# A change to a kernel

A Trainium2 kernel in Tile for eight cores. Each change is traced through the code before it is run; then its result is given, and at the end why.

## The reference

~~~python
import jax, jax.numpy as jnp
from jax import lax
import numpy as np
D_MODEL = 2048
BATCH = 1
SEQ = 256
DEPTH = 1
N_HEADS = 16
HEAD_DIM = 128
ATTN_WIDTH = N_HEADS * HEAD_DIM
MOBA_BLOCK = 256
MOBA_TOPK = 3
Q_CHUNK = 64
CONV_WIDTH = 1024
CONV_KERNEL = 31
D_FF = 5632
LN_EPS = 1e-5
DN_ALPHA = (2 * DEPTH) ** 0.25
DN_BETA = (8 * DEPTH) ** -0.25
IN_SPLITS = [ATTN_WIDTH, ATTN_WIDTH, ATTN_WIDTH, 2 * CONV_WIDTH, D_MODEL, D_MODEL]
IN_COLS = sum(IN_SPLITS)
kernel_name = "moba_conformer_gated_hybrid_deepnorm"
def alibi_slopes():
    return jnp.asarray(np.array([2.0 ** (-8.0 * (h + 1) / N_HEADS) for h in range(N_HEADS)], dtype=np.float32))
def layer_norm(x, g, b):
    xf = x.astype(jnp.float32)
    mu = jnp.mean(xf, -1, keepdims=True)
    var = jnp.mean(jnp.square(xf - mu), -1, keepdims=True)
    return ((xf - mu) * lax.rsqrt(var + LN_EPS)).astype(x.dtype) * g + b
def swiglu(x, wg, wu, wd):
    return (jax.nn.silu(x @ wg) * (x @ wu)) @ wd
def moba_attention(q, k, v):
    B, H, S, Dh = q.shape
    L = MOBA_BLOCK
    nb = -(-S // L)
    pad = ((0, 0), (0, 0), (0, nb * L - S), (0, 0))
    kp = jnp.pad(k, pad)
    vp = jnp.pad(v, pad)
    k_blk = kp.reshape(B, H, nb, L, Dh)
    v_blk = vp.reshape(B, H, nb, L, Dh)
    k_mean = jnp.mean(k_blk.astype(jnp.float32), axis=3)
    q_blk = jnp.arange(S) // L
    gate = jnp.einsum('bhsd,bhnd->bhsn', q.astype(jnp.float32), k_mean)
    past = jnp.arange(nb)[None, :] < q_blk[:, None]
    gate = jnp.where(past, gate, -jnp.inf)
    n_sel = min(MOBA_TOPK, nb)
    _, sel_idx = lax.top_k(gate, n_sel)
    sel_valid = jnp.arange(n_sel)[None, :] < q_blk[:, None]
    scale = HEAD_DIM ** -0.5
    slopes = alibi_slopes()
    sl4 = slopes.reshape(1, H, 1, 1)
    sl5 = slopes.reshape(1, H, 1, 1, 1)
    bi = jnp.arange(B)[:, None, None, None]
    hi = jnp.arange(H)[None, :, None, None]
    def chunk(c):
        t0 = c * Q_CHUNK
        t = t0 + jnp.arange(Q_CHUNK)
        q_c = lax.dynamic_slice_in_dim(q, t0, Q_CHUNK, axis=2)
        idx_c = lax.dynamic_slice_in_dim(sel_idx, t0, Q_CHUNK, axis=2)
        val_c = lax.dynamic_slice_in_dim(sel_valid, t0, Q_CHUNK, axis=0)
        k_sel = k_blk[bi, hi, idx_c]
        v_sel = v_blk[bi, hi, idx_c]
        s_sel = idx_c[..., None] * L + jnp.arange(L)
        sc_sel = jnp.einsum('bhqd,bhqnld->bhqnl', q_c, k_sel).astype(jnp.float32) * scale
        sc_sel = sc_sel - sl5 * (t[:, None, None] - s_sel).astype(jnp.float32)
        sc_sel = jnp.where(val_c[:, :, None], sc_sel, -jnp.inf)
        own0 = (t0 // L) * L
        k_own = lax.dynamic_slice_in_dim(kp, own0, L, axis=2)
        v_own = lax.dynamic_slice_in_dim(vp, own0, L, axis=2)
        s_own = own0 + jnp.arange(L)
        sc_own = jnp.einsum('bhqd,bhld->bhql', q_c, k_own).astype(jnp.float32) * scale
        sc_own = sc_own - sl4 * (t[:, None] - s_own[None, :]).astype(jnp.float32)
        sc_own = jnp.where(s_own[None, :] <= t[:, None], sc_own, -jnp.inf)
        scores = jnp.concatenate([sc_sel.reshape(B, H, Q_CHUNK, n_sel * L), sc_own], axis=-1)
        p = jax.nn.softmax(scores, axis=-1)
        p_sel = p[..., :n_sel * L].reshape(B, H, Q_CHUNK, n_sel, L).astype(v.dtype)
        p_own = p[..., n_sel * L:].astype(v.dtype)
        return (jnp.einsum('bhqnl,bhqnld->bhqd', p_sel, v_sel)
                + jnp.einsum('bhql,bhld->bhqd', p_own, v_own))
    outs = lax.map(chunk, jnp.arange(S // Q_CHUNK))
    return outs.transpose(1, 2, 0, 3, 4).reshape(B, H, S, Dh)
def conformer_conv(u, w_dw, b_dw, ln_g, ln_b, w_pw2):
    a, g = jnp.split(u, 2, axis=-1)
    h = a * jax.nn.sigmoid(g)
    h = lax.conv_general_dilated(h, w_dw, window_strides=(1,), padding=[(CONV_KERNEL - 1, 0)],
                                 dimension_numbers=('NWC', 'WIO', 'NWC'),
                                 feature_group_count=CONV_WIDTH) + b_dw
    h = jax.nn.silu(layer_norm(h, ln_g, ln_b))
    return h @ w_pw2
def token_mixer(h, w_in, conv_dw, conv_db, conv_ln_g, conv_ln_b, w_conv_out, w_attn_out, w_out):
    B, S, _ = h.shape
    z = h @ w_in
    q, k, v, u, ga, gc = jnp.split(z, list(np.cumsum(IN_SPLITS)[:-1]), axis=-1)
    to_heads = lambda t: t.reshape(B, S, N_HEADS, HEAD_DIM).transpose(0, 2, 1, 3)
    o = moba_attention(to_heads(q), to_heads(k), to_heads(v))
    y_attn = o.transpose(0, 2, 1, 3).reshape(B, S, ATTN_WIDTH) @ w_attn_out
    y_conv = conformer_conv(u, conv_dw, conv_db, conv_ln_g, conv_ln_b, w_conv_out)
    merged = jax.nn.sigmoid(ga) * y_attn + jax.nn.sigmoid(gc) * y_conv
    return merged @ w_out
def setup_float32(seed: int = 0) -> dict:
    key = jax.random.key(0)
    ks = jax.random.split(key, 24)
    f32 = jnp.float32
    nrm = lambda k, shape, s: jax.random.normal(k, shape, f32) * s
    gain = lambda k, n: 1.0 + nrm(k, (DEPTH, n), 0.02)
    bias = lambda k, n: nrm(k, (DEPTH, n), 0.02)
    return {
        "x": jax.random.normal(ks[0], (BATCH, SEQ, D_MODEL), f32),
        "ln1_g": gain(ks[1], D_MODEL), "ln1_b": bias(ks[2], D_MODEL),
        "ffn1_wg": nrm(ks[3], (DEPTH, D_MODEL, D_FF), D_MODEL ** -0.5),
        "ffn1_wu": nrm(ks[4], (DEPTH, D_MODEL, D_FF), D_MODEL ** -0.5),
        "ffn1_wd": nrm(ks[5], (DEPTH, D_FF, D_MODEL), DN_BETA * D_FF ** -0.5),
        "w_in": nrm(ks[6], (DEPTH, D_MODEL, IN_COLS), D_MODEL ** -0.5),
        "conv_dw": nrm(ks[7], (DEPTH, CONV_KERNEL, 1, CONV_WIDTH), CONV_KERNEL ** -0.5),
        "conv_db": bias(ks[8], CONV_WIDTH),
        "conv_ln_g": gain(ks[9], CONV_WIDTH), "conv_ln_b": bias(ks[10], CONV_WIDTH),
        "w_conv_out": nrm(ks[11], (DEPTH, CONV_WIDTH, D_MODEL), DN_BETA * CONV_WIDTH ** -0.5),
        "w_attn_out": nrm(ks[12], (DEPTH, ATTN_WIDTH, D_MODEL), DN_BETA * ATTN_WIDTH ** -0.5),
        "w_out": nrm(ks[13], (DEPTH, D_MODEL, D_MODEL), DN_BETA * D_MODEL ** -0.5),
        "ln2_g": gain(ks[14], D_MODEL), "ln2_b": bias(ks[15], D_MODEL),
        "ffn2_wg": nrm(ks[16], (DEPTH, D_MODEL, D_FF), D_MODEL ** -0.5),
        "ffn2_wu": nrm(ks[17], (DEPTH, D_MODEL, D_FF), D_MODEL ** -0.5),
        "ffn2_wd": nrm(ks[18], (DEPTH, D_FF, D_MODEL), DN_BETA * D_FF ** -0.5),
        "ln3_g": gain(ks[19], D_MODEL), "ln3_b": bias(ks[20], D_MODEL),
    }
def reference_float32(x, ln1_g, ln1_b, ffn1_wg, ffn1_wu, ffn1_wd, w_in, conv_dw, conv_db, conv_ln_g, conv_ln_b,
              w_conv_out, w_attn_out, w_out, ln2_g, ln2_b, ffn2_wg, ffn2_wu, ffn2_wd, ln3_g, ln3_b):
    h = x
    for l in range(DEPTH):
        h = layer_norm(DN_ALPHA * h + 0.5 * swiglu(h, ffn1_wg[l], ffn1_wu[l], ffn1_wd[l]), ln1_g[l], ln1_b[l])
        mix = token_mixer(h, w_in[l], conv_dw[l], conv_db[l], conv_ln_g[l], conv_ln_b[l],
                          w_conv_out[l], w_attn_out[l], w_out[l])
        h = layer_norm(DN_ALPHA * h + mix, ln2_g[l], ln2_b[l])
        h = layer_norm(DN_ALPHA * h + 0.5 * swiglu(h, ffn2_wg[l], ffn2_wu[l], ffn2_wd[l]), ln3_g[l], ln3_b[l])
    return h
_drawn_inputs = setup_float32
def setup_float32(seed=0):
    import zlib
    import numpy as np
    out = dict(_drawn_inputs(seed))
    spreads = {}
    factors = {'ln1_g': 2.681,
     'ln1_b': 2.69,
     'conv_db': 8.0,
     'conv_ln_g': 160.699,
     'conv_ln_b': 168.867,
     'ln2_g': 2.757,
     'ln2_b': 2.718,
     'ln3_g': 24.644,
     'ln3_b': 24.365}
    for name, (base, spread) in spreads.items():
        noise = np.random.default_rng([zlib.crc32(name.encode()), seed]).standard_normal(out[name].shape)
        drawn = base * np.exp(spread * noise) if base else spread * noise
        out[name] = __import__('jax').numpy.asarray(drawn.astype(out[name].dtype))
    for name, factor in factors.items():
        out[name] = (out[name] * factor).astype(out[name].dtype)
    return out
def setup_inputs():
    return {k: jnp.asarray(v).astype(jnp.bfloat16) for k, v in setup_float32(0).items()}
def reference(**inputs):
    out = reference_float32(**{k: v.astype(jnp.float32) for k, v in inputs.items()})
    return jax.tree.map(lambda v: v.astype(jnp.bfloat16), out)
~~~

## The kernel

This version passes the check below. Parts that the changes do not touch are left out, as marked.

~~~python
import numpy as np
import concourse.bass as bass
from concourse import mybir
BF = mybir.dt.bfloat16
F32 = mybir.dt.float32
I32 = mybir.dt.int32
ACT = mybir.ActivationFunctionType
OP = mybir.AluOpType
ALPHA = 2.0 ** 0.25
EPS = 1e-5
SCALE = 128.0 ** -0.5
NEG = -1e30
IN_FLIGHT = 1500000, 1100000
ET = mybir.EngineType
EIGHT = ("core_a", "core_b", "hbm")
def input_shard_spec():
    col3 = (None, None, EIGHT)
    row3 = (None, EIGHT, None)
    col2 = (None, EIGHT)
    return {
        "ffn1_wg": col3, "ffn1_wu": col3, "ffn1_wd": row3,
        "ffn2_wg": col3, "ffn2_wu": col3, "ffn2_wd": row3,
# ... lines 23 to 25 left out
    }
def play(steps, inserts=()):
    inserts = sorted(inserts, key=lambda t: t[0])
    n = 0
    for i, step in enumerate(steps):
        while n < len(inserts) and inserts[n][0] <= i:
            inserts[n][1]()
            n += 1
        step()
    for _, fn in inserts[n:]:
        fn()
class Kernel:
# ... lines 38 to 41 left out
    def sb(self, shape, dt, name, tag=None, bufs=None):
        kw = {}
        if tag:
            kw["tag"] = tag
        if bufs:
            kw["bufs"] = bufs
        return self.pool.tile(shape, dt, name=name, **kw)
    def bank(self, shape, dt=F32):
        self.count += 1
        return self.psum.tile(shape, dt, name=f"ps{self.count}", tag="bank", bufs=8)
    def mm(self, out, lhsT, rhs, start, stop, shared=True):
        self.nc.tensor.matmul(out, lhsT=lhsT, rhs=rhs, start=start, stop=stop, skip_group_check=shared)
    def load(self, out, in_, after=None):
        inst = self.nc.sync.dma_start(out=out, in_=in_)
        size = 2 * int(np.prod(out.shape))
        waits = [after] if after is not None else []
        total = size
        for old, n in reversed(self.loads):
            total += n
            if total > IN_FLIGHT[self.calm]:
                waits.append(old)
                break
        for w in waits:
            self.tc.add_manual_dep(inst.ins, w.name,
                                   mybir.DependencyInfo(mybir.DependencyClass.Sync, mybir.DependencyReason.DATA),
                                   reason="weight loads are paced")
        self.loads.append((inst.ins, size))
    def setup(self):
        nc, ins = self.nc, self.ins
        self.loads, self.calm = [], 0
        self.oxt = [self.sb([128, 2048], BF, f"ox{h}") for h in range(2)]
        self.ox = [t[:].rearrange("p (r m t) -> p r m t", m=2, t=128) for t in self.oxt]
        self.xin = self.sb([128, 16, 2, 128], BF, "xin", tag="w_q")
        self.load_first(0, 2)
        self.load_x(2, 4)
        nc.scalar.preload_act_table_set("exp_and_others")
        idf = self.sb([128, 128], F32, "idf")
        self.ident = self.sb([128, 128], BF, "ident")
        nc.gpsimd.memset(idf[:], 0.0)
        nc.gpsimd.affine_select(out=idf[:], in_=idf[:], compare_op=OP.not_equal, fill=1.0, base=0,
                                pattern=[[-1, 128]], channel_multiplier=1)
        self.idf = idf
        self.ones = self.sb([128, 128], BF, "ones")
        nc.vector.memset(self.ones[:], 1.0)
        self.srow = []
        for h in range(2):
            t = self.sb([128, 256], F32, f"srow{h}")
            nc.vector.memset(t[:], 0.0)
            self.srow.append(t)
        nc.vector.tensor_copy(self.ident[:], idf[:])
        self.load_small()
        self.avg = {}
        for d in (2048, 1024):
            self.avg[d] = self.sb([128, 128], F32, f"avg{d}")
            nc.gpsimd.memset(self.avg[d][:], 1.0 / d)
        self.taps = self.sb([128, 4, 8], F32, "taps")
        nc.gpsimd.memset(self.taps[:], 0.0)
        self.hs = self.sb([128, 4, 288], BF, "hs")
        nc.gpsimd.memset(self.hs[:], 0.0)
        s = self.sb
        self.rv = [s([128, 8, 256], BF, f"rv{h}") for h in range(2)]
        self.hx = [s([128, 8, 16, 16], BF, f"hx{h}") for h in range(2)]
        self.cx = [s([128, 8, 128], BF, f"cx{h}") for h in range(2)]
        self.shared = self.rv + self.hx + self.oxt + self.cx + self.srow
    def load_x(self, lo, hi):
        n = hi - lo
        view = self.xin[:].rearrange("p k h d -> p (k h d)")[:, lo * 256:hi * 256]
        self.nc.sync.dma_start(out=view.rearrange("p (h d) -> p h d", h=2),
                               in_=self.ins["x"][0].rearrange("(h p) d -> p h d", p=128)[:, :, lo * 128:hi * 128])
        self.xn.update({k: (view.rearrange("p (h d) -> p h d", h=2), k - lo) for k in range(lo, hi)})
    def load_first(self, lo, hi):
        if lo == 0:
            self.ga, self.ua, self.xn = [], [], {}
            self.load_x(0, 2)
        i, k = lo // 4, lo % 4
        if k == 0:
            self.ga.append(self.sb([128, 4, 768], BF, f"g1a{i}", tag=f"ga{i}"))
            self.ua.append(self.sb([128, 4, 384], BF, f"u1a{i}", tag=f"ua{i}"))
        ks = slice(k, k + hi - lo)
        self.load(self.ga[i][:, ks, 0:448], self.gu_src(1, "wg")[:, lo:hi, 0:448])
        self.load(self.ua[i][:, ks], self.gu_src(1, "wu")[:, lo:hi, 0:384])
    def load_small(self):
        nc, ins = self.nc, self.ins
        rows = self.sb([98, 128], BF, "rows")
        at = 0
        self.vec = {}
        for n, k in (("conv_dw", 31), ("ln1_g", 16), ("ln1_b", 16), ("ln2_g", 16), ("ln2_b", 16),
                     ("conv_db", 1), ("conv_ln_g", 1), ("conv_ln_b", 1)):
            src = ins[n][0, :, 0, :] if n == "conv_dw" else ins[n][0].rearrange("(k p) -> k p", p=128)
            nc.gpsimd.dma_start(out=rows[at:at + k, :], in_=src)
            self.vec[n] = at
            at += k
        self.rows = rows
        self.rows3 = self.sb([8, 2, 256], BF, "rows3")
        for i, n in enumerate(("ln3_g", "ln3_b")):
            nc.gpsimd.dma_start(out=self.rows3[:, i, :], in_=ins[n][0].rearrange("(c j) -> c j", j=256))
        slopes = np.array([[2.0 ** (-8.0 * (2 * r + h + 1) / 16) for h in range(2)] for r in range(8)], np.float32)
        tab = nc.inline_tensor(slopes, name="alibi_slopes")
        self.slope = self.sb([128, 2], F32, "slope")
        pid = nc.gpsimd.partition_id()
        nc.gpsimd.dma_start(out=self.slope[:], in_=tab[bass.ds(pid, 1), :].to_broadcast([128, 2]))
    def gu_src(self, which, n):
        return self.ins[f"ffn{which}_" + n][0].rearrange("(k p) n -> p k n", p=128)
    def load_gu_a(self, which, pieces, after=None):
        if 0 in pieces:
            self.ga, self.ua = [], []
        for i in pieces:
            self.ga.append(self.sb([128, 4, 768], BF, f"g{which}a{i}", tag=f"ga{i}"))
            self.ua.append(self.sb([128, 4, 384], BF, f"u{which}a{i}", tag=f"ua{i}"))
            for k in (0, 2):
                ks = slice(4 * i + k, 4 * i + k + 2)
                self.load(self.ga[i][:, k:k + 2, 0:448], self.gu_src(which, "wg")[:, ks, 0:448],
                          after if k == 0 else None)
                self.load(self.ua[i][:, k:k + 2], self.gu_src(which, "wu")[:, ks, 0:384])
    def load_gu_b(self, which, after=None):
        for i in range(4):
            self.load(self.ga[i][:, :, 448:768], self.gu_src(which, "wu")[:, 4 * i:4 * i + 4, 384:704],
                      after if i == 0 else None)
    def load_gu_c(self, which, after=None):
        self.gb = self.sb([128, 16, 256], BF, f"g{which}b", tag="gb")
        for j in range(4):
            ks = slice(4 * j, 4 * j + 4)
            self.load(self.gb[:, ks], self.gu_src(which, "wg")[:, ks, 448:704], after if j == 0 else None)
    def load_wd(self, which, after=None):
        src = self.ins[f"ffn{which}_wd"][0]
        self.wd = []
        self.wd5 = self.sb([128, 1024], BF, f"wd{which}_5", tag="wd5")
        for c in range(2):
            self.load(self.wd5[64 * c:64 * c + 64], src[384:448, 1024 * c:1024 * c + 1024], after if c == 0 else None)
        for i, lo in enumerate((0, 128, 256, 448, 576)):
            t = self.sb([128, 2048], BF, f"wd{which}_{i}", tag=f"wd{i}")
            for c in range(2):
                cols = slice(1024 * c, 1024 * c + 1024)
                self.load(t[:, cols], src[lo:lo + 128, cols])
            self.wd.append(t)
    def load_mixer(self, names):
        w = self.ins["w_in"][0].rearrange("(k p) n -> p k n", p=128)
        base = {"q": (0, 256), "k": (2048, 256), "v": (4096, 256), "a": (6144, 128), "g": (7168, 128),
                "ga": (8192, 256), "gc": (10240, 256)}
        for item in names:
            name, after = item if isinstance(item, tuple) else (item, None)
            n, j = name[:-1], int(name[-1])
            lo, cols = base[n]
            off = bass.ds(self.pid_sp * cols + lo, cols)
            if n not in self.w:
                if n in ("ga", "gc"):
                    self.w[n] = [self.sb([128, 8, cols], BF, f"w_{n}{i}", tag=f"wd{i + (2 if n == 'gc' else 0)}")[:]
                                 for i in range(2)]
                else:
                    t = self.sb([128, 16, cols], BF, f"w_{n}", tag=f"w_{n}")
                    self.w[n] = [t[:, 0:8], t[:, 8:16]]
# ... lines 193 to 195 left out
    def load_outs(self):
        for n, key, k, tag in (("ao", "w_attn_out", 16, "o0"), ("co", "w_conv_out", 8, "wd4")):
            t = self.sb([128, k, 256], BF, f"w_{n}", tag=tag)
            src = self.ins[key][0].rearrange("(k p) n -> p k n", p=128)
            for j in range(k // 4):
                self.load(t[:, 4 * j:4 * j + 4], src[:, 4 * j:4 * j + 4])
            self.w[n] = t
        self.wo = []
        src = self.ins["w_out"][0]
        wo = self.sb([128, 2, 2048], BF, "w_wo", tag="o2")
        for m in range(2):
            for c in range(2):
                cols = slice(1024 * c, 1024 * c + 1024)
                self.load(wo[:, m, cols], src[m * 128:(m + 1) * 128, cols])
            self.wo.append(wo[:, m])
    def warm(self, n):
        ps = self.bank([128, 128])
        for _ in range(n):
            self.mm(ps[:], self.ones[:], self.ones[:], True, True)
    def constants(self):
        nc, ins = self.nc, self.ins
        ps = self.bank([128, 128], BF)
# ... lines 218 to 244 left out
        for u in range(2):
            nc.vector.tensor_copy(self.place[:, u, 16 * u:16 * u + 16], self.sel[:])
    def ln3_vectors(self):
        nc = self.nc
        spread = self.sb([8, 8, 16], BF, "spread")
        nc.vector.tensor_copy(spread[:], self.ident[0:8, 0:8].unsqueeze(2).to_broadcast([8, 8, 16]))
        ps = self.bank([128, 2, 256])
        self.mm(ps[:].rearrange("p a j -> p (a j)"), spread[:].rearrange("q c t -> q (c t)"),
                self.rows3[:].rearrange("q a j -> q (a j)"), True, True)
        self.ln3 = self.sb([128, 2, 256], BF, "ln3")
        nc.scalar.copy(self.ln3[:], ps[:])
        self.lng3, self.lnb3 = self.ln3[:, 0, :], self.ln3[:, 1, :]
# ... lines 257 to 271 left out
    def c(self, name, k=1):
        at = self.vec[name]
        return self.col[:, at:at + k]
    def bcast(self, dst, src, pattern, **sizes):
        sem = self.sems.pop()
        inc = self.cc.remote_dma_broadcast_einops(dst, src, remote_sem=sem, repeat=pattern, sizes=sizes or None)
        self.cc.wait_inc(sem, inc, acquire=[dst])
    def rstd(self, key, ps, n, fill=lambda: None, between=()):
        nc = self.nc
        v, y, a = (self.sb([128, n], F32, f"v{i}_{key}", tag=f"v{i}_{n}", bufs=2)[:] for i in range(3))
        nc.scalar.activation(a, ps[:, 0:n], ACT.Square)
        fill()
        other = iter(between)
        step = lambda: next(other, lambda: None)()
        nc.vector.scalar_tensor_tensor(out=v, in0=ps[:, n:2 * n], scalar=EPS, in1=a, op0=OP.add, op1=OP.subtract)
        step()
        nc.vector.tensor_scalar(out=v, in0=v, scalar1=EPS, scalar2=None, op0=OP.max)
        step()
        nc.vector.tensor_scalar(out=y.bitcast(I32), in0=v.bitcast(I32), scalar1=-0.5, scalar2=1597463007.0,
                                op0=OP.mult, op1=OP.add)
        for _ in range(2):
            step()
            nc.vector.scalar_tensor_tensor(out=a, in0=y, scalar=-0.5, in1=y, op0=OP.mult, op1=OP.mult)
            step()
            nc.vector.tensor_tensor(out=a, in0=a, in1=v, op=OP.mult)
            step()
            nc.vector.scalar_tensor_tensor(out=y, in0=a, scalar=1.5, in1=y, op0=OP.add, op1=OP.mult)
        for fn in other:
            fn()
        return y
    def conv_stats(self, h, zz):
        nc = self.nc
        st = self.bank([128, 256])
        self.mm(st[:], self.ones[:], zz[:].rearrange("p a t -> p (a t)"), True, True)
        row = self.sb([1, 256], F32, f"row{h}", tag="row")
        nc.scalar.copy(row[:], st[0:1, :])
        self.bcast(self.srow[h][0:8, :], row[:], "R p f -> S (R p) f")
    def out_banks(self):
        return [(lo, n, self.bank([128, n, 128])) for lo, n in ((0, 4), (4, 4), (8, 4), (12, 2), (14, 2))]
    def rs_send(self, key, h, banks, natural=False):
        nc = self.nc
        src = self.sb([128, 2048], BF, f"rs_{key}{h}", tag="rs")
        sem = self.sems.pop()
        inc = 0
        sent = 0
        for b, (lo, n, ps) in enumerate(banks):
            if natural:
                out, in_ = src[:, lo * 128:(lo + n) * 128], ps[:].rearrange("p n t -> p (n t)")
            else:
                out = src[:].rearrange("p (r k t) -> p k r t", k=16, t=16)[:, lo:lo + n]
                in_ = ps[:].rearrange("p k (r t) -> p k r t", t=16)
            last = (nc.scalar.copy if b % 2 == 0 else nc.vector.tensor_copy)(out, in_)
            if natural and b in (1, 2, 4):
                done = lo + n
                inc += self.cc.remote_dma_broadcast_einops(
                    self.rv[h][:, sent // 2:done // 2].rearrange("p x j -> p (x j)"),
                    src[:, sent * 128:done * 128], remote_sem=sem,
                    rearrange="R (S t) n -> S (R t) n", sizes=dict(t=16))
                sent = done
        if not natural:
            inc = self.cc.remote_dma_broadcast_einops(self.rv[h][:], src[:].rearrange("p (r f) -> p r f", r=8),
                                                      remote_sem=sem, rearrange="R (x f) S n -> S (R f) x n",
                                                      sizes=dict(f=16))
        self.cc.wait_inc(sem, inc, acquire=[self.rv[h][:]])
        return last.ins
    def rs_sum(self, h, ps=None):
        onto = ps is not None
        if not onto:
            ps = self.bank([128, 256])
        for u in range(2):
            for b in range(4):
                self.mm(ps[32 * b:32 * b + 32, :], self.place[:, u, :], self.rv[h][:, 2 * b + u, :],
                        u == 0 and not onto, u == 1)
        return ps
    def ln_begin(self, key, h, resid, scale):
        nc = self.nc
        tot = self.rs_sum(h)
        z = self.sb([128, 256], F32, f"z_{key}{h}", tag="z", bufs=2)
        sq = self.sb([128, 256], F32, f"sq_{key}{h}", tag="sq")
        st = self.sb([128, 2, 16], F32, f"st_{key}{h}", tag="st", bufs=2)
        nc.vector.scalar_tensor_tensor(out=z[:], in0=tot[:], scalar=scale, in1=resid, op0=OP.mult, op1=OP.add)
        nc.scalar.activation(sq[:], z[:], ACT.Square)
        for n, t in enumerate((z, sq)):
            nc.vector.tensor_reduce(out=st[:, n, :], in_=t[:].rearrange("p (k t) -> p t k", t=16),
                                    axis=mybir.AxisListType.X, op=OP.add)
        return z, st
    def ln_end(self, key, h, z, st, parts=1, after_center=lambda: None, between=()):
        nc = self.nc
        ps = self.bank([128, 32])
        self.mm(ps[:], self.avg[2048][:], st[:].rearrange("p a t -> p (a t)"), True, True)
        z3 = z[:].rearrange("p (k t) -> p k t", t=16)
        ln = "ln1" if key == "n1" else "ln2"
        mu = self.sb([128, 16], F32, f"mu_{key}{h}", tag="mu16", bufs=2)
        def over_k(ap, n=16):
            return ap.unsqueeze(1).to_broadcast([128, n, 16])
        def over_t(name, lo=0, n=16):
            return self.c(name, 16)[:, lo:lo + n].unsqueeze(2).to_broadcast([128, n, 16])
        def center():
            nc.scalar.copy(mu[:], ps[:, 0:16])
            nc.gpsimd.tensor_tensor(out=z3, in0=z3, in1=over_k(mu[:]), op=OP.subtract)
            nc.gpsimd.tensor_tensor(out=z3, in0=z3, in1=over_t(ln + "_g"), op=OP.mult)
            after_center()
        rstd = self.rstd(f"{key}{h}", ps, 16, center, between=between)
        own = self.sb([128, 256], BF, f"own_{key}{h}")
        own3 = own[:].rearrange("p (k t) -> p k t", t=16)
        n = 16 // parts
        spans = [slice(lo, lo + n) for lo in range(0, 16, n)]
        for at in spans:
            nc.vector.tensor_tensor(out=z3[:, at], in0=z3[:, at], in1=over_k(rstd, n), op=OP.mult)
        for at in spans:
            self.ln_last = nc.vector.tensor_tensor(out=own3[:, at], in0=z3[:, at], in1=over_t(ln + "_b", at.start, n),
                                                   op=OP.add).ins
            self.bcast(self.hx[h][:, :, at, :].rearrange("p r k t -> p r (k t)"), own[:, at.start * 16:at.stop * 16],
                       "R p f -> S p R f")
        return own
    def gu_weights(self, s, i, k):
        j, k4 = k // 4, k % 4
        if i == 5:
            return self.ga[j][:, k4, 384:512]
        if i < 3:
            return (self.ua if s else self.ga)[j][:, k4, i * 128:(i + 1) * 128]
        if s:
            return self.ga[j][:, k4, 512 + (i - 3) * 128:512 + (i - 2) * 128]
        return self.gb[:, k, (i - 3) * 128:(i - 2) * 128]
    def gu_steps(self, i, rhs, ps):
        return [lambda s=s, k=k: self.mm(ps[:, s, :], self.gu_weights(s, i, k), rhs(k), k == 0, k == 15)
                for s in ((0, 1) if i < 3 else (1, 0) if i < 5 else (0,)) for k in range(16)]
    def act_fn(self, i, ps, n, out):
        nc = self.nc
        t = self.sb([128, 256], F32, "gt", tag="gt", bufs=2)
        p = 128 if i < 5 else 64
        nc.scalar.activation(t[0:p, 0:n], ps[0:p, 0, :], ACT.Tanh, scale=0.5)
        if i < 5:
            up = ps[:, 1, :]
        else:
            u = self.sb([64, 128], F32, "u5", tag="u5")
            nc.scalar.copy(u[:], ps[64:128, 0, :])
            up = u[:]
        nc.vector.scalar_tensor_tensor(out=t[0:p, 0:n], in0=t[0:p, 0:n], scalar=1.0, in1=ps[0:p, 0, :], op0=OP.add,
                                       op1=OP.mult)
        nc.vector.tensor_tensor(out=out[0:p], in0=t[0:p, 0:n], in1=up, op=OP.mult)
        if i == 5:
            nc.vector.tensor_tensor(out=out[64:128], in0=t[0:64, 0:n], in1=up, op=OP.mult)
    def down(self, h, natural, inserts=(), early=0):
        banks = self.out_banks()
        steps = []
        tok = slice(h * 128, (h + 1) * 128)
        def add(bank, lo, n, w, a, first, last):
            at, _, ps = bank
            if natural:
                steps.append(lambda: self.mm(ps[:, lo - at:lo - at + n].rearrange("p n t -> p (n t)"), a, w, first, last))
            else:
                for j in range(n):
                    steps.append(lambda j=j: self.mm(ps[:, lo - at + j, :], w[:, j * 128:(j + 1) * 128], a,
                                                     first and lo + j == at, last))
        pair = [(0, 4, 0), (8, 4, 2), (4, 4, 1), (12, 2, 3), (14, 2, 4)] if natural else \
               [(8 * c + n, 1, 2 * c + n // 4 + (n // 6 if c else 0)) for n in range(8) for c in range(2)]
        for lo, n, b in pair:
            c = lo // 8
            rows = slice(64 * c, 64 * c + 64)
            add(banks[b], lo, n, self.wd5[rows, (lo - 8 * c) * 128:(lo - 8 * c + n) * 128], self.act[5][rows, tok], True, False)
        order = [(b, i) for i in range(early) for b in banks]
        order += [(b, i) for b in banks for i in range(early, 5)]
        for b, i in order:
            lo, n, _ = b
            add(b, lo, n, self.wd[i][:, lo * 128:(lo + n) * 128], self.act[i][:, tok], False, i == 4)
        play(steps, inserts)
        return banks
    def proj_steps(self, n, h, ps, cols):
        w, hx = self.w[n], self.hx[h]
        return [lambda k=k, m=m: self.mm(ps[:, m, :], w[k // 8][:, k % 8, m * 128:(m + 1) * 128], hx[:, :, k, :], k == 0, k == 15)
                for m in range(cols // 128) for k in range(16)]
    def attn_scores(self, h):
        nc = self.nc
        nk = 128 * (h + 1)
        ps = self.bank([128, 2, nk])
        for hd in range(2):
            for b in range(h + 1):
                self.mm(ps[:, hd, b * 128:(b + 1) * 128], self.q[h][:, hd, :], self.k[b][:, hd, :], True, True)
        s = self.sb([128, 2, nk], F32, f"s{h}", tag=f"s{h}")
        nc.vector.scalar_tensor_tensor(out=s[:], in0=ps[:], scalar=SCALE, in1=self.bias[:, :, 256 - nk:256],
                                       op0=OP.mult, op1=OP.add)
        mx = self.sb([128, 2], F32, f"mxs{h}")
        nc.vector.tensor_reduce(out=mx[:], in_=s[:], axis=mybir.AxisListType.X, op=OP.max, negate=True)
        sm = self.sb([128, 2], F32, f"sms{h}")
        p = self.sb([128, 2, nk], BF, f"p{h}", tag=f"p{h}")
        for hd in range(2):
            nc.scalar.activation(p[:, hd, :], s[:, hd, :], ACT.Exp, bias=mx[:, hd:hd + 1],
                                 accum_out=sm[:, hd:hd + 1])
        nc.vector.reciprocal(sm[:], sm[:])
        for hd in range(2):
            nc.scalar.activation(p[:, hd, :], p[:, hd, :], ACT.Copy, scale=sm[:, hd:hd + 1])
        self.p[h] = p
    def attn_transpose(self, h):
        nc = self.nc
        nb = h + 1
        vs = self.bank([128, 2, 128], BF)
        for hd in range(2):
            nc.tensor.transpose(vs[:, hd, :], self.vT[h][:, hd, :], self.ident[:])
        v = self.sb([128, 256], BF, f"vn{h}")
        nc.scalar.copy(v[:], vs[:].rearrange("p a t -> p (a t)"))
        self.v[h] = v
        ps = self.bank([128, 2, nb, 128], BF)
        for hd in range(2):
            for b in range(nb):
                nc.tensor.transpose(ps[:, hd, b, :], self.p[h][:, hd, b * 128:(b + 1) * 128], self.ident[:])
        pt = self.sb([128, 2, nb, 128], BF, f"pt{h}", tag=f"pt{h}")
        nc.vector.tensor_copy(pt[:], ps[:])
        self.pt[h] = pt
    def attn_pv(self, h):
        nc = self.nc
        nb = h + 1
        ps = self.bank([128, 2, 128])
        for hd in range(2):
            for b in range(nb):
                self.mm(ps[:, hd, :], self.v[b][:, hd * 128:(hd + 1) * 128], self.pt[h][:, hd, b, :],
                        b == 0, b == nb - 1)
        o = self.sb([128, 2, 128], BF, f"oT{h}")
        nc.scalar.copy(o[:], ps[:])
        self.bcast(self.ox[h], o[:], "R p m t -> S p R m t")
# ... lines 492 to 498 left out
    def conv_shift(self, h, shifts):
        nc, hc = self.nc, self.glu[h]
        copies = []
        for sh in shifts:
            for g in range(4):
                at = 30 + h * 128 - sh
                out, in_ = self.hs[32 * sh:32 * sh + 32, g, at:at + 128], hc[32 * g:32 * g + 32, :]
                copy = nc.gpsimd.tensor_copy if sh == 3 else nc.vector.tensor_copy
                copies.append(lambda copy=copy, out=out, in_=in_: copy(out, in_))
        return copies
    def conv_taps(self, h):
        nc = self.nc
        ps = self.bank([128, 128])
        for m in range(8):
            for g in range(4):
                at = h * 128 + 4 * m
                self.mm(ps[32 * g:32 * g + 32, :], self.cw[:, 8 * g + m, :], self.hs[:, g, at:at + 128], m == 0, m == 7)
        zz = self.sb([128, 2, 128], BF, f"zc{h}")
        nc.scalar.activation(zz[:, 0, :], ps[:], ACT.Identity, bias=self.c("conv_db"))
        nc.scalar.activation(zz[:, 1, :], zz[:, 0, :], ACT.Square)
        self.zc[h] = zz
    def conv_end(self, h, between=()):
        nc = self.nc
        cb = self.bank([128, 256])
        self.mm(cb[:], self.avg[1024][:], self.srow[h][:], True, True)
        n = self.sb([128, 128], F32, f"cn{h}", tag="cn")
        rstd = self.rstd(f"cv{h}", cb, 128, lambda: nc.vector.tensor_tensor(
            out=n[:], in0=self.zc[h][:, 0, :], in1=cb[:, 0:128], op=OP.subtract), between=between)
        nc.vector.scalar_tensor_tensor(out=n[:], in0=n[:], scalar=self.c("conv_ln_g"), in1=rstd,
                                       op0=OP.mult, op1=OP.mult)
        nc.vector.tensor_scalar(out=n[:], in0=n[:], scalar1=self.c("conv_ln_b"), scalar2=None, op0=OP.add)
        self.cn[h] = n
    def conv_end_pool(self, h):
        nc, zc = self.nc, self.zc[h]
        cb = self.bank([128, 256])
        self.mm(cb[:], self.avg[1024][:], self.srow[h][:], True, True)
        v, y, a, n, cs = (self.sb([128, 128], F32, f"cp{i}")[:] for i in range(5))
        mom = self.sb([128, 256], F32, "cpm")
        nc.scalar.copy(mom[:], cb[:])
        p = nc.gpsimd
        p.tensor_tensor(out=n, in0=zc[:, 0, :], in1=mom[:, 0:128], op=OP.subtract)
        p.tensor_tensor(out=a, in0=mom[:, 0:128], in1=mom[:, 0:128], op=OP.mult)
        p.tensor_tensor(out=v, in0=mom[:, 128:256], in1=a, op=OP.subtract)
        p.tensor_scalar(out=v, in0=v, scalar1=0.0, scalar2=EPS, op0=OP.max, op1=OP.add)
        p.tensor_scalar(out=y.bitcast(I32), in0=v.bitcast(I32), scalar1=-0.5, scalar2=1597463007.0,
                        op0=OP.mult, op1=OP.add)
        yield
        for _ in range(2):
            p.tensor_tensor(out=a, in0=y, in1=y, op=OP.mult)
            p.tensor_tensor(out=a, in0=a, in1=v, op=OP.mult)
            p.tensor_scalar(out=a, in0=a, scalar1=-0.5, scalar2=1.5, op0=OP.mult, op1=OP.add)
            p.tensor_tensor(out=y, in0=a, in1=y, op=OP.mult)
        p.tensor_tensor(out=n, in0=n, in1=y, op=OP.mult)
        p.tensor_scalar(out=n, in0=n, scalar1=self.c("conv_ln_g"), scalar2=self.c("conv_ln_b"), op0=OP.mult,
                        op1=OP.add)
        yield
        th = self.sb([128, 128], F32, f"cth{h}", tag="cth")
        nc.scalar.activation(th[:], n, ACT.Tanh, scale=0.5)
        cs = self.sb([128, 128], BF, f"cs{h}")
        p.tensor_tensor(out=a, in0=th[:], in1=n, op=OP.mult)
        self.cs_last = p.tensor_tensor(out=cs[:], in0=a, in1=n, op=OP.add).ins
        self.bcast(self.cx[h][:], cs[:], "R p t -> S p R t")
    def conv_out(self, h):
        nc, n = self.nc, self.cn[h]
# ... lines 563 to 571 left out
    def out_steps(self, n, rhs, nk, m, ps):
        return [lambda k=k: self.mm(ps, self.w[n][:, k, m * 128:(m + 1) * 128], rhs(k), k == 0, k == nk - 1)
                for k in range(nk)]
    def merge(self, h, m, ps):
        nc = self.nc
        ta, tcv = self.tg["ga", h][:, m, :], self.tg["gc", h][:, m, :]
        if m == 0:
            self.mg[h] = self.sb([128, 2, 128], BF, f"mg{h}")
        stt = nc.vector.scalar_tensor_tensor
        return [lambda: stt(out=ta, in0=ta, scalar=1.0, in1=ps[:, 0, :], op0=OP.add, op1=OP.mult),
                lambda: stt(out=tcv, in0=tcv, scalar=1.0, in1=ps[:, 1, :], op0=OP.add, op1=OP.mult),
                lambda: stt(out=self.mg[h][:, m, :], in0=tcv, scalar=0.5, in1=ta, op0=OP.mult, op1=OP.add)]
# ... lines 584 to 590 left out
    def body(self):
# ... lines 592 to 617 left out
        pieces = [(0, 2), (2, 4), (4, 8), (8, 12), (12, 16)]
        transpose_x(0, 2)
        self.warm(6)
        for n, (lo, hi) in enumerate(pieces):
# ... lines 622 to 632 left out
        for h in range(2):
            nc.vector.tensor_scalar(out=xa[h][:].rearrange("p (k t) -> p k t", t=16),
                                    in0=xt[:, :, bass.ds(self.pid_dve * 16 + h * 128, 16)],
                                    scalar1=ALPHA, scalar2=None, op0=OP.mult)
        def gu1(i, h, inserts=()):
            ps = self.bank([128, 2, 128])
            play(self.gu_steps(i, lambda k: xt[:, k, h * 128:(h + 1) * 128], ps), inserts)
            self.act_fn(i, ps, 128, self.act[i][:, h * 128:(h + 1) * 128])
        own, own2, zst = [None, None], [None, None], {}
        def begin(key, h, resid, scale):
            zst[key, h] = self.ln_begin(key, h, resid, scale)
# ... lines 644 to 653 left out
        gu1(4, 1, [(16, lambda: begin("n1", 0, xa[0][:], 0.25))])
        banks = self.down(1, False, [(14, lambda: end1(0))])
        sent = self.rs_send("n1", 1, banks)
        self.load_mixer([("k0", self.ln_last), ("k1", sent), "v0", "v1", "ga0", "ga1"])
        self.q, self.k, self.v, self.vT, self.p, self.pt, self.zc, self.tg, self.mg, self.cn, self.glu = ({} for _ in range(11))
        def qkv(h, n, inserts=()):
            ps = self.bank([128, 2, 128])
            play(self.proj_steps(n, h, ps[:], 256), inserts)
            t = self.sb([128, 2, 128], BF, f"{n}{h}")
            nc.scalar.copy(t[:], ps[:])
            getattr(self, {"v": "vT"}.get(n, n))[h] = t
        def ug(h, inserts=()):
            ps = self.bank([128, 2, 128])
            steps = self.proj_steps("a", h, ps[:, 0:1], 128) + self.proj_steps("g", h, ps[:, 1:2], 128)
            play(steps, inserts)
            self.conv_glu(h, ps)
        def gate(h, n, inserts=()):
            ps = self.bank([128, 2, 128])
            play(self.proj_steps(n, h, ps, 256), inserts)
            self.gates(h, ps, n)
        def aout(h, inserts=(), among=None):
            ps = [self.bank([128, 2, 128]) for _ in range(2)]
            steps = []
            for m in range(2):
                steps += self.out_steps("ao", lambda k: self.ox[h][:, k // 2, k % 2, :], 16, m, ps[m][:, 0, :])
                steps += self.out_steps("co", lambda k: self.cx[h][:, k, :], 8, m, ps[m][:, 1, :])
            if among is None:
                play(steps, list(inserts) + [(24, lambda: play(self.merge(h, 0, ps[0])))])
                play(self.merge(h, 1, ps[1]))
                return
            play(steps[:12], inserts)
            among([lambda: play(steps[12:24])] + self.merge(h, 0, ps[0])
                  + [lambda: play(steps[24:])] + self.merge(h, 1, ps[1]))
        def end2(h, **kw):
            own2[h] = self.ln_end("n2", h, *zst["n2", h], **kw)
        def ow(h, inserts=()):
            banks = self.out_banks()
            steps = []
            for m in range(2):
                for lo, n, ps in banks:
                    for j in range(n):
                        steps.append(lambda j=j, lo=lo, ps=ps, m=m: self.mm(
                            ps[:, j, :], self.wo[m][:, (lo + j) * 128:(lo + j + 1) * 128], self.mg[h][:, m, :],
                            m == 0 and j == 0, m == 1))
            play(steps, inserts)
            return self.rs_send("n2", h, banks)
        ha = [self.sb([128, 256], F32, f"ha{h}") for h in range(2)]
        ug(0)
        qkv(0, "q", [(16, lambda: begin("n1", 1, xa[1][:], 0.25))])
        qkv(0, "k", [(8, lambda: end1(1, after_center=lambda: play(self.conv_shift(0, (3,))),
                                      between=self.conv_shift(0, (0, 1, 2))))])
        self.calm = 1
        self.load_mixer([("gc0", self.ln_last), "gc1"])
        self.load_outs()
        self.load_gu_a(2, (0, 1, 2))
        qkv(0, "v", [(8, lambda: self.attn_scores(0)), (24, lambda: self.conv_taps(0))])
        gate(0, "ga", [(16, lambda: self.conv_stats(0, self.zc[0]))])
        ug(1, [(0, lambda: self.attn_transpose(0))])
        play(self.conv_shift(1, (3,)))
        qkv(1, "q", [(0, lambda: self.attn_pv(0)), (2, lambda: self.conv_end(0, self.conv_shift(1, (0, 1, 2))))])
        qkv(1, "k", [(24, lambda: self.conv_taps(1))])
        for h in range(2):
            nc.gpsimd.tensor_scalar(out=ha[h][:], in0=own[h][:], scalar1=ALPHA, scalar2=None, op0=OP.mult)
        qkv(1, "v", [(3, lambda: self.conv_stats(1, self.zc[1])), (3, lambda: self.conv_out(0)),
                     (8, lambda: self.attn_scores(1))])
        conv1 = self.conv_end_pool(1)
        gate(0, "gc", [(16, lambda: next(conv1))])
        aout(0, [(0, lambda: self.attn_transpose(1)), (22, lambda: self.attn_pv(1))])
        next(conv1)
        ow(0)
        gate(1, "ga", [(16, lambda: next(conv1, None))])
        self.load_gu_a(2, (3,), self.cs_last)
        self.load_gu_b(2)
        gate(1, "gc", [(18, lambda: begin("n2", 0, ha[0][:], 0.5))])
        aout(1, among=lambda ops: end2(0, parts=2, between=ops))
        self.load_gu_c(2, self.ln_last)
        self.load_wd(2)
        ow(1)
        self.ln3_vectors()
        self.warm(8)
        self.act = [self.sb([128, 256], BF, f"act2_{i}", tag=f"act{i}") for i in range(6)]
        def gu2(i, h, inserts=()):
            ps = self.bank([128, 2, 128])
            play(self.gu_steps(i, lambda k: self.hx[h][:, :, k, :], ps), inserts)
            self.act_fn(i, ps, 128, self.act[i][:, h * 128:(h + 1) * 128])
        hnb = self.sb([128, 256], BF, "hnb")
        def natural(h):
            ps = self.bank([128, 2, 128], BF)
            v = self.sb([128, 2, 128], BF, f"op{h}", tag="op")
            nc.gpsimd.tensor_copy(v[:].rearrange("p m (c t) -> p m c t", t=16),
                                  own2[h][:].rearrange("p (c m t) -> p m c t", m=2, t=16))
            for m in range(2):
                nc.tensor.transpose(ps[:, m, :], v[:, m], self.ident[:])
            t = self.sb([128, 256], F32, f"hn{h}", tag=f"xa{h}")
            nc.scalar.activation(t[:], ps[:].rearrange("p m t -> p (m t)"), ACT.Copy, scale=ALPHA)
            if h == 1:
                nc.scalar.copy(hnb[:], ps[:].rearrange("p m t -> p (m t)"))
            return t
        gu2(0, 0)
        gu2(1, 0)
# ... lines 754 to 758 left out
        def final_a(h):
            z = self.sb([128, 256], F32, f"z_n3{h}", tag="z", bufs=2)
            sq = self.sb([128, 256], F32, f"sq_n3{h}", tag="sq")
            st = self.sb([128, 2], F32, f"st_n3{h}")
            if h == 1:
                self.rs_sum(h, zps)
            tot = self.rs_sum(h)
            nc.vector.scalar_tensor_tensor(out=z[:], in0=tot[:], scalar=0.25, in1=hn[h][:], op0=OP.mult, op1=OP.add,
                                           accum_out=st[:, 0:1])
            if h == 1:
                nc.scalar.activation(sq[:], zps[:], ACT.Square, scale=0.25, accum_out=st[:, 1:2])
            else:
                nc.scalar.activation(sq[:], z[:], ACT.Square, accum_out=st[:, 1:2])
            zst[h] = z, st
        def final_b(h):
            z, st = zst[h]
            ps = self.bank([128, 2])
            self.mm(ps[:], self.same[:].rearrange("p c t -> p (c t)"), st[:], True, True)
            mu = self.sb([128, 1], F32, f"mu{h}")
            def center():
                nc.vector.scalar_tensor_tensor(out=z[:], in0=z[:], scalar=mu[:], in1=self.lng3, op0=OP.subtract,
                                               op1=OP.mult)
            nc.vector.tensor_copy(mu[:], ps[:, 0:1])
            if h == 0:
                rstd = self.rstd(f"n3{h}", ps, 1, center)
            else:
                nv, rstd = (self.sb([128, 1], F32, f"nv{i}")[:] for i in range(2))
                nc.vector.scalar_tensor_tensor(out=nv, in0=mu[:], scalar=mu[:], in1=ps[:, 1:2], op0=OP.mult,
                                               op1=OP.subtract)
                nc.vector.tensor_scalar(out=nv, in0=nv, scalar1=0.0, scalar2=None, op0=OP.min)
                nc.scalar.activation(nv, nv, ACT.Ln, bias=self.eps[:], scale=-1.0)
                center()
                nc.scalar.activation(rstd, nv, ACT.Exp, scale=-0.5)
            y = self.sb([128, 256], BF, f"y{h}")
            nc.vector.scalar_tensor_tensor(out=y[:], in0=z[:], scalar=rstd, in1=self.lnb3, op0=OP.mult, op1=OP.add)
            parts = 4 if h else 1
            n = 8 // parts
            for i in range(parts):
                cols = slice(256 * n * i, 256 * n * (i + 1))
                self.bcast(self.oxt[h][:, cols], y[16 * n * i:16 * n * (i + 1), :], "R (c t) j -> S (R t) (c j)",
                           t=16, j=256, c=n)
                (nc.sync if i % 2 == 0 else nc.scalar).dma_start(
                    out=self.out[0, h * 128:(h + 1) * 128, cols], in_=self.oxt[h][:, cols])
        self.rs_send("n3", 0, self.down(0, True), True)
        gu2(0, 1)
        gu2(1, 1)
        hn[1] = natural(1)
        gu2(2, 1, [(24, lambda: final_a(0))])
        gu2(5, 1)
        gu2(3, 1, [(24, lambda: final_b(0))])
        gu2(4, 1)
        b1 = self.down(1, True)
        nc.scalar.preload_act_table_set("natural_log_exp_and_others")
        self.rs_send("n3", 1, b1, True)
        zps = self.bank([128, 256])
        for i in range(2):
            self.mm(zps[:], self.resid[:, i, :], hnb[:], i == 0, False)
        self.warm(22)
        final_a(1)
        final_b(1)
# ... lines 819 to 823 left out
~~~

## The check

Each version is built for the chip and then run in the instruction-level simulator with its race detector on. The run must end, and the outputs must be finite and agree with the reference within bounds. A version can fail by a data race, a semaphore race, a deadlock, NaN or inf, wrong values, a read of memory that it has not written, or a refusal by the build. The simulator fills memory that was never written with NaN and refuses most reads of bytes that still belong to an earlier tile. Tile gives a tile its slot at its first write; tiles of one tag take their slots in the order in which the code first writes them, while other ready work may be reordered; a deadlock over slots is found when the kernel is built.

## Change 1, to the kernel above

~~~diff
--- before.py
+++ after.py
@@ -85,15 +85,13 @@
         nc.vector.memset(self.ones[:], 1.0)
         self.srow = []
         for h in range(2):
-            t = self.sb([128, 256], F32, f"srow{h}")
-            nc.vector.memset(t[:], 0.0)
-            self.srow.append(t)
+            self.srow.append(self.sb([8, 2, 256], BF, f"srow{h}"))
         nc.vector.tensor_copy(self.ident[:], idf[:])
         self.load_small()
-        self.avg = {}
-        for d in (2048, 1024):
-            self.avg[d] = self.sb([128, 128], F32, f"avg{d}")
-            nc.gpsimd.memset(self.avg[d][:], 1.0 / d)
+        self.avg = self.sb([128, 128], F32, "avg")
+        nc.gpsimd.memset(self.avg[:], 1.0 / 2048)
+        self.avg_conv = self.sb([8, 128], BF, "avg_conv")
+        nc.gpsimd.memset(self.avg_conv[:], 1.0 / 1024)
         self.taps = self.sb([128, 4, 8], F32, "taps")
         nc.gpsimd.memset(self.taps[:], 0.0)
         self.hs = self.sb([128, 4, 288], BF, "hs")
@@ -153,10 +151,10 @@
                 self.load(self.ga[i][:, k:k + 2, 0:448], self.gu_src(which, "wg")[:, ks, 0:448],
                           after if k == 0 else None)
                 self.load(self.ua[i][:, k:k + 2], self.gu_src(which, "wu")[:, ks, 0:384])
-    def load_gu_b(self, which, after=None):
-        for i in range(4):
+    def load_gu_b(self, which, pieces=range(4), after=None):
+        for i in pieces:
             self.load(self.ga[i][:, :, 448:768], self.gu_src(which, "wu")[:, 4 * i:4 * i + 4, 384:704],
-                      after if i == 0 else None)
+                      after if i == pieces[0] else None)
     def load_gu_c(self, which, after=None):
         self.gb = self.sb([128, 16, 256], BF, f"g{which}b", tag="gb")
         for j in range(4):
@@ -303,9 +301,16 @@
         nc = self.nc
         st = self.bank([128, 256])
         self.mm(st[:], self.ones[:], zz[:].rearrange("p a t -> p (a t)"), True, True)
-        row = self.sb([1, 256], F32, f"row{h}", tag="row")
-        nc.scalar.copy(row[:], st[0:1, :])
-        self.bcast(self.srow[h][0:8, :], row[:], "R p f -> S (R p) f")
+        row = self.sb([1, 2, 256], BF, f"row{h}", tag="row")
+        nc.vector.tensor_copy(row[:, 0, :], st[0:1, :])
+        nc.vector.tensor_tensor(out=row[:, 1, :], in0=st[0:1, :], in1=row[:, 0, :], op=OP.subtract)
+        self.bcast(self.srow[h][:].rearrange("q a f -> q (a f)"), row[:].rearrange("p a f -> p (a f)"),
+                   "R p f -> S (R p) f")
+    def conv_moments(self, h):
+        cb = self.bank([128, 256])
+        for i in range(2):
+            self.mm(cb[:], self.avg_conv[:], self.srow[h][:, i, :], i == 0, i == 1)
+        return cb
     def out_banks(self):
         return [(lo, n, self.bank([128, n, 128])) for lo, n in ((0, 4), (4, 4), (8, 4), (12, 2), (14, 2))]
     def rs_send(self, key, h, banks, natural=False):
@@ -358,7 +363,7 @@
     def ln_end(self, key, h, z, st, parts=1, after_center=lambda: None, between=()):
         nc = self.nc
         ps = self.bank([128, 32])
-        self.mm(ps[:], self.avg[2048][:], st[:].rearrange("p a t -> p (a t)"), True, True)
+        self.mm(ps[:], self.avg[:], st[:].rearrange("p a t -> p (a t)"), True, True)
         z3 = z[:].rearrange("p (k t) -> p k t", t=16)
         ln = "ln1" if key == "n1" else "ln2"
         mu = self.sb([128, 16], F32, f"mu_{key}{h}", tag="mu16", bufs=2)
@@ -519,8 +524,7 @@
         self.zc[h] = zz
     def conv_end(self, h, between=()):
         nc = self.nc
-        cb = self.bank([128, 256])
-        self.mm(cb[:], self.avg[1024][:], self.srow[h][:], True, True)
+        cb = self.conv_moments(h)
         n = self.sb([128, 128], F32, f"cn{h}", tag="cn")
         rstd = self.rstd(f"cv{h}", cb, 128, lambda: nc.vector.tensor_tensor(
             out=n[:], in0=self.zc[h][:, 0, :], in1=cb[:, 0:128], op=OP.subtract), between=between)
@@ -530,8 +534,7 @@
         self.cn[h] = n
     def conv_end_pool(self, h):
         nc, zc = self.nc, self.zc[h]
-        cb = self.bank([128, 256])
-        self.mm(cb[:], self.avg[1024][:], self.srow[h][:], True, True)
+        cb = self.conv_moments(h)
         v, y, a, n, cs = (self.sb([128, 128], F32, f"cp{i}")[:] for i in range(5))
         mom = self.sb([128, 256], F32, "cpm")
         nc.scalar.copy(mom[:], cb[:])
@@ -682,8 +685,8 @@
                 play(self.merge(h, 1, ps[1]))
                 return
             play(steps[:12], inserts)
-            among([lambda: play(steps[12:24])] + self.merge(h, 0, ps[0])
-                  + [lambda: play(steps[24:])] + self.merge(h, 1, ps[1]))
+            among([lambda: play(steps[12:24])] + self.merge(h, 0, ps[0]) + [lambda: play(steps[24:])])
+            play(self.merge(h, 1, ps[1]))
         def end2(h, **kw):
             own2[h] = self.ln_end("n2", h, *zst["n2", h], **kw)
         def ow(h, inserts=()):
@@ -707,7 +710,7 @@
         self.load_outs()
         self.load_gu_a(2, (0, 1, 2))
         qkv(0, "v", [(8, lambda: self.attn_scores(0)), (24, lambda: self.conv_taps(0))])
-        gate(0, "ga", [(16, lambda: self.conv_stats(0, self.zc[0]))])
+        gate(0, "ga", [(24, lambda: self.conv_stats(0, self.zc[0]))])
         ug(1, [(0, lambda: self.attn_transpose(0))])
         play(self.conv_shift(1, (3,)))
         qkv(1, "q", [(0, lambda: self.attn_pv(0)), (2, lambda: self.conv_end(0, self.conv_shift(1, (0, 1, 2))))])
@@ -721,20 +724,23 @@
         aout(0, [(0, lambda: self.attn_transpose(1)), (22, lambda: self.attn_pv(1))])
         next(conv1)
         ow(0)
-        gate(1, "ga", [(16, lambda: next(conv1, None))])
+        gate(1, "ga", [(16, lambda: next(conv1, None)), (16, self.ln3_vectors)])
         self.load_gu_a(2, (3,), self.cs_last)
-        self.load_gu_b(2)
+        self.load_gu_b(2, (0, 1))
         gate(1, "gc", [(18, lambda: begin("n2", 0, ha[0][:], 0.5))])
         aout(1, among=lambda ops: end2(0, parts=2, between=ops))
-        self.load_gu_c(2, self.ln_last)
+        self.load_gu_b(2, (2, 3), self.ln_last)
+        self.load_gu_c(2)
         self.load_wd(2)
         ow(1)
-        self.ln3_vectors()
-        self.warm(8)
+        self.warm(6)
         self.act = [self.sb([128, 256], BF, f"act2_{i}", tag=f"act{i}") for i in range(6)]
         def gu2(i, h, inserts=()):
             ps = self.bank([128, 2, 128])
-            play(self.gu_steps(i, lambda k: self.hx[h][:, :, k, :], ps), inserts)
+            steps = self.gu_steps(i, lambda k: self.hx[h][:, :, k, :], ps)
+            if i == 0 and h == 0:
+                steps = steps[0:8] + steps[16:24] + steps[8:16] + steps[24:32]
+            play(steps, inserts)
             self.act_fn(i, ps, 128, self.act[i][:, h * 128:(h + 1) * 128])
         hnb = self.sb([128, 256], BF, "hnb")
         def natural(h):
@@ -799,7 +805,7 @@
                            t=16, j=256, c=n)
                 (nc.sync if i % 2 == 0 else nc.scalar).dma_start(
                     out=self.out[0, h * 128:(h + 1) * 128, cols], in_=self.oxt[h][:, cols])
-        self.rs_send("n3", 0, self.down(0, True), True)
+        self.rs_send("n3", 0, self.down(0, True, early=4), True)
         gu2(0, 1)
         gu2(1, 1)
         hn[1] = natural(1)
~~~

### Trace

1. The diff, hunk by hunk.
 - setup: `srow` becomes two `[8, 2, 256]` BF tiles with no memset. The `avg` dictionary becomes one F32 tile, plus `avg_conv` `[8, 128]` BF filled with 1/1024.
 - `load_gu_b`: gains `pieces`; the `after` test uses `pieces[0]`.
 - `conv_stats`: `row` becomes `[1, 2, 256]` BF, a high and a low part, both written by Vector. The broadcast covers all of `srow[h]`. A new `conv_moments` sums two BF matmuls in one bank.
 - `ln_end`, `conv_end`, `conv_end_pool`: take the new names.
 - `aout`: the last merge leaves the `among` list.
 - Schedule: `conv_stats(0)` moves from step 16 to 24; `ln3_vectors` moves into `gate(1, "ga")`; `load_gu_b(2)` is split in two; `warm(8)` becomes `warm(6)`.
 - `gu2`: for `i == 0 and h == 0` the 32 matmuls are reordered in one PSUM bank.
 - The first `down(0, True)` of the second FFN takes `early=4`.

2. Is a part of `srow` read before anyone writes it? The old matmul contracted 128 partitions and needed zeros in 8..127. The new one contracts `avg_conv[:]`, 8 partitions, with `self.srow[h][:, i, :]`, also 8. The broadcast destination is `srow[h][:]` flattened to `[8, 512]`, and the pattern `R p f -> S (R p) f` with R = 8, p = 1 fills 8 rows of 512. Every byte read is therefore delivered, and `wait_inc(..., acquire=[dst])` orders the reader behind the arrival. Removing the memset removes only a local write of those bytes; `rv`, `hx` and `cx` are shared tiles created without a printed memset in the same way.

3. Are the new Vector operands legal and precise? `tensor_tensor(out=row[:, 1, :], in0=st[0:1, :], in1=row[:, 0, :])` has one PSUM input and one SBUF input. The Trainium skill allows at most one tensor input from PSUM, and this has exactly one. The output goes to SBUF, so the 4-byte PSUM write rule is not involved. High plus low part keep about 16 bits of the sum; 1/1024 is a power of two and exact in BF. The message is 512 × 2 = 1024 bytes, the same as 256 × 4 before.

4. `conv_moments`: two matmuls into `cb[:]`, start at i = 0 and stop at i = 1, on the same 256 F32 columns. The second adds onto the first in issue order. `cb[:, 0:128]` is the mean and `cb[:, 128:256]` the second moment, as `rstd` and `conv_end_pool` read them. No other matmul opens a group in that bank between them.

5. `avg` names: the printed users are `ln_end` with `self.avg[:]` and `conv_moments` with `self.avg_conv[:]`, both written by GpSimd memset in setup. Lines of `constants` are left out, so other users cannot be seen.

6. `load_gu_b(2, (0, 1))`: i = 0 and 1 write columns 448:768 of `ga[0]` and `ga[1]`. Later, `(2, 3)` with `self.ln_last` puts the dependence on i = 2, since `pieces[0]` is 2. All four `ga` tiles exist by then: pieces 0 to 2 and piece 3 come from earlier `load_gu_a` calls. Could the wait on `ln_last` close a cycle? That instruction is the last Vector add in `end2(0)`; it needs `rs_send` data for half 0 and matmuls using weights already loaded. The later weights on the sync queue are needed only by the second FFN, so no edge comes back. Other calls of `load_gu_b` lie in left-out body lines.

7. `aout(1, among=...)`: `ops` now has 1 + 3 + 1 = 5 entries. `rstd` calls `step()` 2 + 2·3 = 8 times, so all five run and the default covers the rest. `play(self.merge(h, 1, ps[1]))` then runs after `end2`, before `ow(1)` reads `mg[1]`. Steps 24 to 47 for `ps[1]` were issued in the fifth entry. The order holds.

8. `ln3_vectors` at step 16 of `gate(1, "ga")`: it reads `rows3` and `ident`, both made in setup, and takes one further bank of eight. Its matmul has its own bank, so its start flag does not reach the gate's accumulation. The reader is `final_b`, much later.

9. `down(0, True, early=4)`: the `wd5` matmul of each of the five banks starts that bank over its full output (512, 512, 512, 256, 256 columns). Then i = 0..3 visit all banks, and i = 4 finishes each. No second start falls in any bank; every later call passes `first` False. The per-bank order of contributions is unchanged and the sums are complete.

10. The reorder in `gu2(0, 0)`. `ps = self.bank([128, 2, 128])` is 2 × 128 × 4 = 1024 bytes per partition, inside one 2 KiB bank. For i = 0, `gu_steps` lists s = 0 with k = 0..15 at positions 0..15 and s = 1 with k = 0..15 at 16..31. The start argument is `k == 0` for each s, so positions 0 and 16 both start. New order:
 - positions 0..7: s = 0, k = 0..7; columns 0..127 hold the partial gate sum and their bits are set.
 - position 16: s = 1, k = 0, start True; positions 17..23 follow.
 - position 8: s = 0, k = 8, start False.
 Does the start at position 16 touch columns 0..127? The Trainium skill's PSUM page states that a starting matmul clears the written bits of the whole 2 KiB bank on each quadrant written, and that two groups open at once in one bank and quadrant that both start lose the first group's partial sum. Both outputs cover 128 partitions, so all four quadrants are shared.

11. Following it: at position 8 the bits of columns 0..127 are clear, so k = 8 overwrites the sum of k = 0..7 and k = 9..15 add to it. The gate ends as the sum over k = 8..15 only. The s = 1 group has no start after its own, so positions 24..31 accumulate properly. Before the change, s = 0 was finished before the start of s = 1, and a cleared bit did no harm as data stays. Would the group check refuse it? `mm` passes `skip_group_check=shared`, True by default, so the group check is off and does not report it. `ow` and `down` guard against this case with `m == 0 and j == 0` and `lo + j == at`; `gu_steps` does not.

12. Size of the error: `act_fn` uses `ps[:, 0, :]` for both tanh and product, so 128 of 704 hidden columns per core, on all eight cores, are computed from half the contraction for tokens 0..127. About 18 % of the second FFN's hidden units are wrong there. That branch enters with 0.5 beside `ALPHA * h`, and layer norm then scales by gains near 24. An error of order ten percent of the output is expected, with every number finite.

13. Weighing: steps 2 to 9 show no race, hang or unwritten read on the printed lines. Step 10 is certain on every schedule, as TensorE writes land in issue order. The forecast is wrong values in the first 128 tokens.

Verdict before the run: it gives wrong values (chance of passing: 4 in 100).

### Result

The version gave wrong values.

~~~text
AssertionError: relative error 9.017788e-02 > 2e-2
assert 0.09017788125595319 < 0.02
~~~

## Trying a fix

Steps 10 and 11 found this fault. The message's relative error of 9.017788e-02, against the bound 2e-2, fits the gate sum that `gu2(0, 0)` loses when position 16 starts again in the half-finished bank. A repair can let only that bank's first matmul start; the interleaving can stay.

~~~diff
--- before.py
+++ after.py
@@ -399,6 +399,7 @@
             return self.ga[j][:, k4, 512 + (i - 3) * 128:512 + (i - 2) * 128]
         return self.gb[:, k, (i - 3) * 128:(i - 2) * 128]
-    def gu_steps(self, i, rhs, ps):
-        return [lambda s=s, k=k: self.mm(ps[:, s, :], self.gu_weights(s, i, k), rhs(k), k == 0, k == 15)
+    def gu_steps(self, i, rhs, ps, mixed=False):
+        return [lambda s=s, k=k: self.mm(ps[:, s, :], self.gu_weights(s, i, k), rhs(k),
+                                         k == 0 and (s == 0 or not mixed), k == 15)
                 for s in ((0, 1) if i < 3 else (1, 0) if i < 5 else (0,)) for k in range(16)]
     def act_fn(self, i, ps, n, out):
@@ -738,5 +739,5 @@
         def gu2(i, h, inserts=()):
             ps = self.bank([128, 2, 128])
-            steps = self.gu_steps(i, lambda k: self.hx[h][:, :, k, :], ps)
+            steps = self.gu_steps(i, lambda k: self.hx[h][:, :, k, :], ps, i == 0 and h == 0)
             if i == 0 and h == 0:
                 steps = steps[0:8] + steps[16:24] + steps[8:16] + steps[24:32]
~~~

For `gu2(0, 0)` the matmul s = 0, k = 0 clears the whole bank on all four quadrants. The first s = 1 matmul then finds clear bits in columns 128..255 and overwrites, and both halves add up all 16 terms. All other callers keep their flags by the default, and no tile or bank is added. What remains is a smaller precision fault hidden behind the large error, perhaps in the high and low parts of `row`, which seems unlikely. Chance of passing: 94 in 100.

The patched version passed the check.

The run confirms the missing half of the gate sum as the fault: with one start in the mixed bank the outputs agree within the bounds. The patch cures it, as the flag is what a chip acts on too, though the patched version was not run on one. The new matmul order and all other hunks stay. Only `gu2(0, 0)` sets `mixed` to True; the other `gu2` calls pass False, and only callers outside `gu2` rely on the default. Passing together does not prove any hunk alone. The precision fault that the forecast feared did not show.

## Why change 1 failed

The deciding rule is on the Trainium skill's PSUM page: a starting matmul clears the written bits, not the data, of the whole bank on every quadrant it writes, and a later matmul without start overwrites where the bit is clear. Before the change each group was complete before the next start. A chip would be harmed too: the same page measured this overwriting on trn2, with no error raised.

The trace in hindsight. The forecast was right. Steps 10 and 11 decided it, and step 12's "order ten percent" agrees with the measured error. One argument is thin: step 2 leans partly on shared tiles made "the same way", though its main reason is the broadcast's full 8 rows and `acquire=[dst]`, which stands. Steps 5 and 6 note possible left-out users of `avg` and `load_gu_b`; the patched version keeps those hunks and passes, which settles both doubts for the simulator. The conclusions of steps 2 to 4 and 7 to 9 hold there too.

To carry over. When a change interleaves two accumulation groups that share a PSUM bank and quadrants, check that no start falls there while another group still has matmuls to come. Giving the start flag only to the first matmul issued there does this, provided that the groups write disjoint columns; on trn2, writing zeros to the region first and starting no matmul also works. Sequential groups with one start each are safe as long as the earlier group is complete at the next start.
